# A change to a kernel

A Trainium2 kernel in raw Bass. Each change is traced through the code before it is run; then its result is given, and at the end why.

## The inputs

From the reference program:

~~~python
D_MODEL = 1024
BATCH = 1
SEQ = 1024
DEPTH = 1
DEC_BATCH = 8
DEC_SEQ = 4
PAST_LEN = 8192
PAGE_SIZE = 128
HEAD_DIM = 64
N_HEADS = 8
D_ATTN = N_HEADS * HEAD_DIM
D_CONV = D_MODEL - D_ATTN
CONV_WIDTH = 3
WINDOWS = (128, 512, 2048)
DILATIONS = (1, 4, 16)
MAX_WINDOW = max(WINDOWS)
Q_BLOCK = 128
D_IN = 3 * D_ATTN + 3 * D_CONV
D_FF = -(-8 * D_MODEL // (3 * 256)) * 256
RMS_EPS = 1e-6
ATTN_SCALE = HEAD_DIM ** -0.5
NEG_INF = -1e30
kernel_name = "hymba_longnet_shortconv_step"
_drawn_inputs = setup_inputs
def setup_inputs(seed: int = 0) -> dict:
    key = jax.random.key(seed)
    ks = jax.random.split(key, 16)
    f32 = jnp.float32
    n_buf = min(MAX_WINDOW, PAST_LEN)
    def nrm(k, shape, scale):
        return jax.random.normal(k, shape, f32) * scale
    return {
        'x_prompt': nrm(ks[0], (BATCH, SEQ, D_MODEL), 1.0),
        'x_sample': nrm(ks[1], (DEC_BATCH, DEC_SEQ, D_MODEL), 1.0),
        'state_attn_k': nrm(ks[2], (DEPTH, DEC_BATCH, n_buf, N_HEADS, HEAD_DIM), 1.0),
        'state_attn_v': nrm(ks[3], (DEPTH, DEC_BATCH, n_buf, N_HEADS, HEAD_DIM), 1.0),
        'state_conv': nrm(ks[4], (DEPTH, DEC_BATCH, CONV_WIDTH - 1, D_CONV), 1.0),
        'norm_mix_g': 1.0 + nrm(ks[5], (DEPTH, D_MODEL), 0.01),
        'w_in': nrm(ks[6], (DEPTH, D_MODEL, D_IN), D_MODEL ** -0.5),
        'w_conv': nrm(ks[7], (DEPTH, CONV_WIDTH, D_CONV), CONV_WIDTH ** -0.5),
        'w_out': nrm(ks[8], (DEPTH, D_ATTN + D_CONV, D_MODEL), (D_ATTN + D_CONV) ** -0.5),
        'norm_ffn_g': 1.0 + nrm(ks[9], (DEPTH, D_MODEL), 0.01),
        'w_gate': nrm(ks[10], (DEPTH, D_MODEL, D_FF), D_MODEL ** -0.5),
        'w_up': nrm(ks[11], (DEPTH, D_MODEL, D_FF), D_MODEL ** -0.5),
        'w_down': nrm(ks[12], (DEPTH, D_FF, D_MODEL), D_FF ** -0.5),
        'norm_final_g': 1.0 + nrm(ks[13], (D_MODEL,), 0.01),
    }
def setup_inputs(seed=0):
    import zlib
    import numpy as np
    out = dict(_drawn_inputs(seed))
    spreads = {}
    factors = {'norm_mix_g': 3.827,
     'norm_ffn_g': 39.864,
     'norm_final_g': 30.028,
     'state_attn_k': 2.942,
     'state_attn_v': 3.572}
    for name, (base, spread) in spreads.items():
        noise = np.random.default_rng([zlib.crc32(name.encode()), seed]).standard_normal(out[name].shape)
        drawn = base * np.exp(spread * noise) if base else spread * noise
        out[name] = __import__('jax').numpy.asarray(drawn.astype(out[name].dtype))
    for name, factor in factors.items():
        out[name] = (out[name] * factor).astype(out[name].dtype)
    return out
~~~

## The kernel

This version passes the check below. Parts that the changes do not touch are left out, as marked.

~~~python
from contextlib import ExitStack
import numpy as np
import concourse.bass as bass
from concourse import mybir
F32 = mybir.dt.float32
F32R = mybir.dt.float32r
I32 = mybir.dt.int32
I16 = mybir.dt.int16
ALU = mybir.AluOpType
ACT = mybir.ActivationFunctionType
AX = mybir.AxisListType
P = 128
D = 1024
KT = D // P
# ... lines 15 to 17 left out
TOK = PROMPT + SAMP
# ... lines 19 to 30 left out
QC = TOK // 4
# ... lines 32 to 52 left out
def build(nc, xT, w, gains, taps, conv_state, state_k, state_v, yT, kT, v_out, conv_tail):
    with ExitStack() as ctx:
        def sb(name, shape, dt=F32):
            return ctx.enter_context(nc.sbuf_tensor(name, shape, dt))
        def sem(name):
            return ctx.enter_context(nc.semaphore(name))
        resid = sb("resid", [P, KT * TOK])
        res = resid[:, :].rearrange("p (k t) -> p k t", k=KT)
        ident = sb("ident", [P, P])
        ones = sb("ones", [P, P])
        g_sb = sb("g_sb", [P, 3, KT])
        r_last = sb("r_last", [P, 4, 3])
# ... lines 65 to 147 left out
        sq_part = [region["e"][:, QC * i:QC * i + QC] for i in range(4)]
        ssum_h = [place(("e", 2)), place(("c", 7))]
        wide = [place(at)[:, P * i:P * i + P] for at in (("c", 6), ("b", 15)) for i in range(3)]
# ... lines 151 to 188 left out
        ps = ctx.enter_context(nc.psum_tensor("ps", [P, 8, 512], F32))
# ... lines 190 to 202 left out
        y_out = sem("y_out")
# ... lines 204 to 213 left out
        ss_done = sem("ss_done")
        half_cols, half_spread = sem("half_cols"), sem("half_spread")
        job_done, gate_done = sem("job_done"), sem("gate_done")
        step_done, tile_done = sem("step_done"), sem("tile_done")
        s_scored, s_turned, s_pv, s_chan = sem("s_scored"), sem("s_turned"), sem("s_pv"), sem("s_chan")
        scored, turned, pv_done = sem("scored"), sem("turned"), sem("pv_done")
        sq_done, root, hi_done = sem("sq_done"), sem("root"), sem("hi_done")
        row_copied, val_copied, h_copied, conv_hi = sem("row_copied"), sem("val_copied"), sem("h_copied"), sem("conv_hi")
        s_exped, s_copied = sem("s_exped"), sem("s_copied")
        exped, act_copied, mix_hi, v_kept = sem("exped"), sem("act_copied"), sem("mix_hi"), sem("v_kept")
        h_sq = sem("h_sq")
        half_hi, half_root = sem("half_hi"), sem("half_root")
        p1_kept, u2_kept, p7_kept, silu1, silu2 = (sem(n) for n in ("p1_kept", "u2_kept", "p7_kept", "silu1", "silu2"))
        down_high, last_sq = sem("down_high"), sem("last_sq")
        dve_chain = sem("dve_chain")
        half_mean, half_rec, half_broad = sem("half_mean"), sem("half_rec"), sem("half_broad")
        mean_sq, y_done, last_done = sem("mean_sq"), sem("y_done"), sem("last_done")
        kept, own_put = sem("kept"), sem("own_put")
        c_used, b_used, tail_done = sem("c_used"), sem("b_used"), sem("tail_done")
        s_biased, s_weighed, s_kept, s_mixed = sem("s_biased"), sem("s_weighed"), sem("s_kept"), sem("s_mixed")
        biased, rec_done = sem("biased"), sem("rec_done")
        dve_copied, mixed, mix_lo = sem("dve_copied"), sem("mixed"), sem("mix_lo")
        h_done, h_ss = sem("h_done"), sem("h_ss")
        last_summed, last_mean, last_root, last_rec, last_broad, last_spread = (
            sem(n) for n in ("last_summed", "last_mean", "last_root", "last_rec", "last_broad", "last_spread"))
        t_made, gate1, gate2, up2, hidden1, hidden2, dve_lo = (
# ... lines 240 to 245 stand in the diff
        def half(h):
            return slice(HT * h, HT * (h + 1))
        def quarter(c):
            return slice(QC * c, QC * (c + 1))
        def two_banks(b):
            return ps[:, b:b + 2, 0:QC]
        def slots(pos, n=1):
            return slice(512 * (pos % SLOTS), 512 * (pos % SLOTS) + 512 * n)
        w_hi_row, w_lo_row = (t[:, :, :].rearrange("p r n -> p (r n)") for t in (w_hi, w_lo))
        def raw(what, f):
            return raws[LOAD[what, f] % RAWS]
        def raw_ready(eng, what, f):
            eng.wait_ge(raw_in[LOAD[what, f] % RAWS], 16 * (LOAD[what, f] // RAWS + 1))
        def split_ready(eng, key):
            if key in DVE_LOWS:
                eng.wait_ge(dve_split, DVE_LOWS.index(key) + 1)
            else:
                eng.wait_ge(half_split, LO_NO[key])
        def half_unit(f, product):
            if f == 0:
                return raw("gate" if product == "G" else "up", f)
            g, u = raw("gate", f), raw("up", f)
            return {"P1": g[:, 0:512], "P2": g[:, 512:1024], "P6": t2, "P7": u[:, 0:512], "P5": t1,
                    "P4": g[:, 512:1024], "P3": u[:, 512:1024]}[product]
        def half_slots(f, product):
            return slots(POS[f, product], 1 if f else 2)
# ... lines 272 to 306 left out
        def out_half(product, m):
            n, h = {"P1": (m, 0), "P2": (m, 0), "P6": (m, 1), "P4": (m, 1), "P5": (m + 4, 1), "P7": (m + 4, 1),
                    "P3": (m + 4, 0)}[product]
            return res[:, n, half(h)].rearrange("p (x t) -> p x t", x=2)
# ... lines 311 to 317 left out
        def _(sp):
# ... lines 319 to 323 left out
            sp.dma_start(g_sb[:, :, :], gains).then_inc(x_in[0], 16)
            sp.dma_start(res[:, 0, :], xT[:, 0, :]).then_inc(x_in[0], 16)
            sp.dma_start(w_stage[:, 0, 0:256], w[0][:, 0:256]).then_inc(part_in, 16)
            sp.dma_start(res[:, 1, :], xT[:, 1, :]).then_inc(x_in[1], 16)
            sp.dma_start(w_stage[:, 0, 256:1024], w[0][:, 256:1024]).then_inc(w_in[0], 16)
            for k in range(2, KT):
                sp.dma_start(res[:, k, :], xT[:, k, :]).then_inc(x_in[k], 16)
# ... lines 331 to 418 left out
            sp.dma_start(conv_tail, tail_sb[:, :, :]).then_inc(y_out, 16)
            for k in range(KT):
                sp.dma_start(res[:, k, :], xT[:, k, :]).then_inc(x_in[k], 16)
            for u in range(OUT0 + 3 + STAGE, FFN0):
                unit(u)
            sp.wait_ge(y_out, 16)
# ... lines 425 to 500 left out
            load_down(3)
            split_ready(sp, (FT - 1, "P4"))
            load_down(4)
            load_down(5)
            split_ready(sp, (FT - 1, "P3"))
            load_down(6)
            load_down(7)
            load_hidden("a22", 0)
            sp.wait_ge(gate_done, GATE_NO[FT - 1, "P2"])
            load_hidden("a11", 1)
            sp.wait_ge(gate_done, GATE_NO[FT - 1, "P6"])
            load_hidden("a21", 0)
            load_hidden("a22", 1)
            load_hidden("a21", 1)
            sp.wait_ge(gate_done, GATE_NO[FT - 1, "P5"])
            load_hidden("a11", 2)
            load_hidden("a21", 2)
            for s in range(DOWN_RAWS, DOWN_RAWS + 4):
                load_down(s)
            store_hidden(0, FT - 1)
            store_hidden(1, FT - 1)
            sp.wait_ge(h_out[1][1], 16 * HK)
            load_hidden("a22", 2)
            for s in range(DOWN_RAWS + 4, DOWN_RAWS + 10):
                load_down(s)
            sp.wait_ge(h_out[0][1], 16 * HK)
            for piece in range(3):
# ... lines 528 to 538 stand in the diff
            chain(pool.memset(ident[:, :], 0.0))
            pool.memset(ones[:, :], 1.0).then_inc(made, 1)
            chain(pool.affine_select(out=ident[:, :], in_=ident[:, :], compare_op=ALU.not_equal, fill=1.0,
                                     base=0, pattern=[[-1, P]], channel_multiplier=1))
            def split(u, slot, stage, arrived, released, hi=None, lo=None):
                pool.wait_ge(w_in[stage], arrived)
                if released is not None:
                    pool.wait_ge(job_done, released)
                    pool.tensor_tensor(gate_cell[:, 0:1], ones[:, 0:1], ones[:, 0:1], ALU.mult)
                hi, lo = (w_hi[:, slot, :], w_lo[:, slot, :]) if hi is None else (hi, lo)
                pool.tensor_copy(hi, w_stage[:, stage, :]).then_inc(w_split, 1)
                pool.wait_ge(w_split, 2 * u + 1)
                pool.tensor_tensor(lo, w_stage[:, stage, :], f32(hi), ALU.subtract).then_inc(w_split, 1)
            def straight(u):
                if QK_UNITS < u < CONV0:
                    split(u, None, u % STAGE, 16 * (u // STAGE + 1), None, v_hi[u - QK_UNITS], v_lo[u - QK_UNITS])
                    return
                before = u - 2 * RING if CONV0 <= u < CONV0 + 2 else u - RING
                if u == CONV0 + 2:
                    before = QK_UNITS
                if u in (OUT0 + 3, OUT0 + 4):
                    split(u, None, u % STAGE, 16 * (u // STAGE + 1), None, *late_units[u - OUT0 - 3])
                    return
                if u >= OUT0 + 5:
                    split(u, u - OUT0 - 5, u % STAGE, 16 * (u // STAGE + 1), jobs_through(u - 5))
                    return
                split(u, u % RING, u % STAGE, 16 * (u // STAGE + 1), jobs_through(before) if u >= RING else None)
# ... lines 566 to 592 left out
            def spread_reciprocals(t):
# ... lines 594 to 599 left out
                pool.tensor_copy(recip[t % 4].rearrange("p (h d) -> p h d", h=2),
                                 row_rec[:, x:x + 2].unsqueeze(2).broadcast_to([P, 2, HD])).then_inc(spread, 1)
# ... lines 602 to 625 left out
            def down_lows(s):
                for x, (source, (hi, lo)) in enumerate(((down_words(s), down_weights(s)), (down_source(s), down_moving(s)))):
# ... lines 628 to 646 left out
            def second_hidden(f):
                pool.wait_ge(silu2, f + 1)
                pool.wait_ge(up2, f)
                pool.tensor_tensor(b2, b2, b3, ALU.mult).then_inc(hidden2, 1)
# ... lines 651 to 656 left out
            weight_low(1, "P1")
            weight_low(1, "P2")
            last_weight_sum(1)
            weight_low(1, "P7")
            weight_low(2, "P1")
            weight_low(1, "P4")
            weight_low(1, "P6")
            weight_low(1, "P3")
            second_hidden(1)
            last_weight_sum(2)
            weight_low(2, "P5")
            weight_low(2, "P4")
            weight_low(2, "P3")
            for f in range(2, FT):
                if f > 2:
                    weight_low(f, "P3")
                if f == FT - 1:
                    for step in range(POOL_STEPS - 1):
                        down_lows(step)
                    second_hidden(f)
                    down_lows(POOL_STEPS - 1)
                else:
                    weight_low(f + 1, "P1")
                    weight_sums(f + 1)
                    weight_low(f + 1, "P2")
                    last_weight_sum(f + 1)
                    for product in ("P6", "P7", "P5"):
# ... lines 684 to 689 stand in the diff
                pe.wait_ge(w_split, 2 * u + 2)
            def three_pass(out, unit_slot, k, wcols, rhs_hi, rhs_lo, first, last):
                hi, lo = w_hi[:, unit_slot, wcols], w_lo[:, unit_slot, wcols]
                pe.matmul(out, hi, rhs_hi, start=first, stop=False)
                pe.matmul(out, hi, rhs_lo, start=False, stop=False)
                return pe.matmul(out, lo, rhs_hi, start=False, stop=last)
            def tile_job(bank, c, slot):
                for k in range(KT):
                    mm = three_pass(ps[:, bank, 0:CH], slot, k, slice(P * k, P * k + P),
                                    act_hi[:, k, cols(c)], act_lo[:, k, cols(c)], k == 0, k == KT - 1)
                mm.then_inc(job_done, 1)
            pe.wait_ge(made, 1)
            pe.wait_ge(part_split, 2)
            for k in range(KT):
                if k == 2:
                    unit_ready(0)
                pe.wait_ge(raw_lo, k + 1)
                for c in range(NC):
                    mm = three_pass(ps[:, IN_BANK + c, 0:CH], 0, k, slice(P * k, P * k + P),
                                    act_hi[:, k, cols(c)], act_lo[:, k, cols(c)], k == 0, k == KT - 1)
                    if k == KT - 1:
                        mm.then_inc(job_done, 1)
            def first_sum(c):
                if c < 2:
                    pe.wait_ge(sq_added, KT - 1)
                else:
                    pe.wait_ge(mean_sq, 1)
                pe.matmul(ps[:, c % 2, 0:CH], ones[:, :], ssum[:, cols(c)], start=True, stop=True).then_inc(ss_done, 1)
            def column_sums():
                pe.wait_ge(mean_sq, 2)
                for tt in range(VT):
                    m = P if tt < VT - 1 else SAMP
                    mm = pe.matmul(ps[0:m, 1, tt:tt + 1], ssum[:, P * tt:P * tt + m], ones[:, 0:1], start=True, stop=True)
# ... lines 723 to 747 left out
            def sample_turn(b):
                first, own = SAMP * (1 - b), KEYS * b
                pe.wait_ge(s_exped, b + 1)
                for i in range(KBLK):
                    mm = pe.transpose(ps[:, i // 4, P * (i % 4):P * (i % 4) + P],
                                      s_row[:, first + P * i:first + P * i + P], ident[:, :])
                pe.transpose(ps[0:SAMP, 1, 384:512], s_row[:, own:own + SAMP], ident[:, :]).then_inc(s_turned, 1)
# ... lines 755 to 794 left out
            def scores(t):
# ... lines 796 to 804 left out
                for x, half in enumerate(sorted(score_halves(t))):
# ... lines 806 to 811 left out
            def turn(t, second=(False, True), heads=(0, 1, 2)):
                for f in range(fills_through(t - 1), fills_through(t)):
# ... lines 814 to 819 left out
                    if h == 2:
                        u = t // 2 - 1
                        pe.wait_ge(spread, 2 * u + 2)
                        for x in range(2):
                            mm = pe.transpose(ps[:, 4 + f % 3, P * x:P * x + P], recip[(2 * u + x) % 4], ident[:, :])
# ... lines 825 to 827 left out
                    for k in range(nk):
                        mm = pe.transpose(ps[:, 4 + f % 3, P * k:P * k + P],
                                          prow(t, h)[:, P * (k0 + k):P * (k0 + k) + P], ident[:, :])
# ... lines 831 to 851 left out
            def out_job(j):
# ... lines 853 to 863 left out
                out = ps[:, j % OUT_BANKS, 0:QC]
                for i, k in enumerate((4, 5, 6, 7, 0, 1, 2, 3)):
# ... lines 866 to 868 left out
                    wk, tk = slice(P * k, P * k + P), quarter(c)
# ... lines 870 to 948 left out
            def last_columns(q):
# ... lines 950 to 952 left out
                for i, o in enumerate(HALF_TILES):
                    at = QC * (q % 2) + o
                    mm = pe.matmul(ps[:, COLUMN_BANK[q], i:i + 1], ssum_h[q // 2][:, at:at + P], ones[:, 0:1],
                                   start=True, stop=True)
                mm.then_inc(last_summed, 1)
            def keep_busy(times):
                pe.wait_ge(last_mean, 2)
                for _ in range(times):
                    pe.matmul(ps[:, 0, 0:P], ones[:, :], ones[:, :], start=True, stop=True)
            def final_columns():
                pe.wait_ge(last_ss, 21)
                for i, o in enumerate(HALF_TILES):
                    pe.matmul(ps[:, 1 + 2 * i, 0:1], ssum_h[1][:, QC + o:QC + o + P], ones[:, 0:1], start=True, stop=False)
                keep_busy(2)
                pe.wait_ge(last_sq, 24)
                for i, o in enumerate(HALF_TILES):
                    mm = pe.matmul(ps[:, 1 + 2 * i, 0:1], sq_part[3][:, o:o + P], ones[:, 0:1], start=False, stop=True)
                mm.then_inc(last_summed, 1)
                keep_busy(7)
            def last_rows(q):
                pe.wait_ge(last_broad, 3 * q + 3)
                if q == 1:
                    pe.wait_ge(down_put, TILES[6] + 3)
                for i, o in enumerate(HALF_TILES):
                    mm = pe.transpose(ps[:, ROW_BANK[q], o:o + P], wide[3 * (q % 2) + i], ident[:, :])
                mm.then_inc(last_spread, 1)
            def half_columns(h):
                pe.wait_ge(h_ss, HALF_END[h])
                for x in range(2):
                    for i, o in enumerate(HALF_TILES):
                        at = HT * h + QC * x + o
                        mm = pe.matmul(ps[:, 4, 3 * x + i:3 * x + i + 1], ssum_o[:, at:at + P], ones[:, 0:1],
                                       start=True, stop=True)
                mm.then_inc(half_cols, 1)
            def half_rows(h):
                pe.wait_ge(half_broad, 6 * h + 6)
                for x in range(2):
                    for i, o in enumerate(HALF_TILES):
                        mm = pe.transpose(ps[:, RSTD_BANK[h] + x, o:o + P], wide_h[:, 3 * x + i, :], ident[:, :])
# ... lines 992 to 998 left out
            def plain_job(product):
# ... lines 1000 to 1012 left out
                for x in range(2):
                    out, tk = ps[:, bank + x, 0:QC], slice(QC * x, QC * x + QC)
# ... lines 1015 to 1027 left out
            def gate_job(f, product):
# ... lines 1029 to 1060 left out
                for x in range(2):
                    out, tk = ps[:, bank + x, 0:QC], slice(QC * x, QC * x + QC)
# ... lines 1063 to 1070 left out
            def bank_free(i, m):
# ... lines 1072 to 1081 left out
                if DOWN_PRODUCTS[i] == "P7" and m == 0:
                    pe.wait_ge(last_done, KT)
            def down_tile(s, m, x):
# ... lines 1085 to 1087 left out
                out, wk, tk = ps[:, 2 * m + x, 0:QC], slice(P * m, P * m + P), slice(QC * x, QC * x + QC)
# ... lines 1089 to 1122 left out
                down_product(i)
            first_pass(4)
            for k in range(HK):
                for m in range(4):
                    mm = down_tile(4 * HK + k, m, 1)
                    if k == HK - 1:
                        mm.then_inc(tile_done, 1)
                if k < HK - 1:
                    mm.then_inc(step_done, 1)
                if k == 3:
                    last_columns(0)
                if k == 6:
                    last_rows(0)
            down_product(5)
            first_pass(6)
            for m in range(4):
                for k in range(HK):
                    mm = down_tile(6 * HK + k, m, 1)
                    if (m, k) == (0, 3):
                        last_columns(1)
                    if (m, k) == (0, 8):
                        last_columns(2)
                    if (m, k) == (1, 6):
                        last_rows(2)
                mm.then_inc(tile_done, 1)
                if m == 0:
# ... lines 1149 to 1154 stand in the diff
                return act.activation(out, in_, ACT.Copy)
            def take_root(c):
                act.wait_ge(mean_sq, c + 1)
                act.activation(r_in[:, cols(c)], r_in[:, cols(c)], ACT.Sqrt).then_inc(root, 1)
            def combo_high(which, y, k, made):
                act.wait_ge(y_done, made)
                copy(which[0][:, k, :], y[:, k, :]).then_inc(hi_done, 1)
            def raw_high(k):
                act.wait_ge(x_in[k], 16 if k else 32)
                act.activation(act_hi[:, k, :], res[:, k, :], ACT.Copy, scale=g_sb[:, 0, k:k + 1]).then_inc(raw_hi, 1)
            def raw_square(k):
                if k >= 3:
                    act.wait_ge(sq_added, k - 2)
                act.activation(sq[k % 2] if k else ssum, res[:, k, :], ACT.Square).then_inc(sq_done, 1)
            for k in range(KT):
                raw_high(k)
            raw_square(0)
            act.wait_ge(w_in[1], 16)
            act.wait_ge(w_split, 2)
            copy(w_hi[:, 1, :], w_stage[:, 1, :]).then_inc(w_split, 1)
            for k in range(1, KT):
                raw_square(k)
            for c in range(NC):
                take_root(c)
            act.wait_ge(col_mean, 1)
            act.activation(r_col[:, :], r_col[:, :], ACT.Sqrt).then_inc(col_root, 1)
            act.wait_ge(col_rec, 1)
# ... lines 1182 to 1198 left out
            def sample_turned(b):
# ... lines 1200 to 1202 left out
                copy(s_turn[:, 0:4, :], ps[:, 0, :].rearrange("p (i r) -> p i r", i=4)).then_inc(s_copied, 1)
                copy(s_turn[:, 4:7, :], ps[:, 1, 0:384].rearrange("p (i r) -> p i r", i=3)).then_inc(s_copied, 1)
                copy(s_turn[0:SAMP, 7, :], ps[0:SAMP, 1, 384:512]).then_inc(s_copied, 1)
            def conv_high(p):
                act.wait_ge(b_used, NC * p + NC)
                copy(pair_hi[:, p, :], acc_c).then_inc(conv_hi, 1)
# ... lines 1209 to 1220 left out
            def turned_copies(t, sums):
                for f in range(fills_through(t - 1), fills_through(t)):
                    if copies(f)[0] == 0 and (FILLS[f][1] == 2) == sums:
# ... lines 1224 to 1229 left out
                        copy(*fill_tiles(f)).then_inc(act_copied, 1)
            def mixed_high(u):
                g, q = u // 4, 256 * (u % 4)
                act.wait_ge(mixed, u + 1)
                copy(act_hi[:, g, q:q + 256], o_mixed[u % 2]).then_inc(mix_hi, 1)
# ... lines 1235 to 1250 left out
            def square(j):
# ... lines 1252 to 1258 left out
                act.activation(ps[:, 5, 0:QC], res[:, n, quarter(c)], ACT.Square).then_inc(h_sq, 1)
            def bank_of(f):
                return 6 if f % 2 else 2
            def keep_p1(f):
# ... lines 1263 to 1265 left out
                copy(b1[f % 2], two_banks(bank_of(f))).then_inc(p1_kept, 1)
            def keep_u2(f):
                act.wait_ge(gate_done, GATE_NO[f, "P6"])
                act.wait_ge(h_out[1][(f - 1) % 2], 16 * ((f - 1) // 2 + 1))
                copy(b2, two_banks(bank_of(f))).then_inc(u2_kept, 1)
            def keep_p7(f):
# ... lines 1272 to 1274 left out
                copy(b3, two_banks(0)).then_inc(p7_kept, 1)
# ... lines 1276 to 1290 left out
            def weight_high(f, product):
# ... lines 1292 to 1298 left out
                copy(w_hi_row[:, half_slots(f, product)], half_unit(f, product)).then_inc(half_hi, 1)
            def down_highs(s):
# ... lines 1301 to 1315 left out
                copy(down_weights(s)[0], down_words(s)).then_inc(down_high, 1)
# ... lines 1317 to 1320 left out
                copy(down_moving(s)[0], down_source(s)).then_inc(down_high, 1)
# ... lines 1322 to 1324 left out
            def half_wide(h):
# ... lines 1326 to 1328 left out
                for i in range(3):
                    act.activation(wide_h[:, i, :], ones[:, :], ACT.Copy, scale=r_half[:, h, i:i + 1]).then_inc(half_broad, 1)
# ... lines 1331 to 1410 left out
            down_highs(0)
            down_highs(1)
            keep_p7(FT - 1)
            down_highs(2)
            down_highs(3)
            silu_second(FT - 1)
            down_highs(4)
            down_highs(5)
            def late_square(h, m):
                act.wait_ge(down_put, (TILES[4] - 4, TILES[6] - 4)[h] + m + 1)
                if h == 0 and m == 0:
                    for i in range(2):
                        act.wait_ge(h_out[0][i], 16 * HK)
                        act.wait_ge(h_out[1][i], 16 * HK)
                if m == 3:
                    act.wait_ge(last_ss, 11 * h + 1)
                elif h:
                    act.wait_ge(last_ss, 11)
                act.activation(sq_half[m % 2] if m else ssum_h[h], res[:, 4 + m, half(h)], ACT.Square).then_inc(last_sq, 1)
            def part_square(q, m):
                act.wait_ge(down_put, PART_PUT[q] + m + 1)
                act.wait_ge(last_ss, 11 * (q // 2) + 3 + (m + 1 if q % 2 else 0))
                act.activation(sq_part[m], res[:, m, quarter(q)], ACT.Square).then_inc(last_sq, 1)
            def last_roots(q):
                act.wait_ge(last_mean, q + 1)
                act.activation(r_last[:, q, :], r_last[:, q, :], ACT.Sqrt).then_inc(last_root, 1)
            def last_wide(q):
# ... lines 1438 to 1444 stand in the diff
                down_highs(step)
                for h, m in LATE_BEHIND.get(step, []):
                    late_square(h, m)
                if step == 48:
                    act.activation(r_last[:, 3, 0:1], ones[:, 0:1], ACT.Sqrt)
                if step == 49:
                    for m in range(4):
                        part_square(0, m)
                for m in PARTS_BEHIND.get(step, []):
                    part_square(1, m)
                if step == 57:
                    last_roots(0)
                if step == 58:
                    last_wide(0)
            for m in range(4):
                part_square(2, m)
            last_roots(1)
            last_wide(1)
            part_square(3, 0)
            last_roots(2)
            last_wide(2)
            for m in range(1, 4):
# ... lines 1467 to 1472 stand in the diff
            def count_steps(out, age, age_n, n_i, a, b, scale):
                yield chain(dve.tensor_scalar(n_i, age_n, 3, None, ALU.bitwise_and))
                yield chain(dve.tensor_scalar(b, n_i, 0.0, None, ALU.is_equal))
                yield chain(dve.scalar_tensor_tensor(a, age, 512.0, b, ALU.is_le, ALU.mult))
                yield chain(dve.scalar_tensor_tensor(a, age, 128.0, a, ALU.is_le, ALU.add))
                yield chain(dve.tensor_scalar(n_i, age_n, 15, None, ALU.bitwise_and))
                yield chain(dve.tensor_scalar(b, n_i, 0.0, None, ALU.is_equal))
                yield chain(dve.scalar_tensor_tensor(b, age, 2048.0, b, ALU.is_le, ALU.mult))
                yield chain(dve.tensor_tensor(a, a, b, ALU.add))
                yield chain(dve.scalar_tensor_tensor(a, age, 0.0, a, ALU.is_ge, ALU.mult))
                yield chain(dve.tensor_scalar(b, a, 0.0, MASKED * scale, ALU.is_equal, ALU.mult))
                yield chain(dve.tensor_scalar(out, a, 2.0, LN2 * scale, ALU.is_equal, ALU.mult))
                yield chain(dve.tensor_tensor(out, out, b, ALU.add))
                yield chain(dve.tensor_scalar(b, a, 3.0, LN3 * scale, ALU.is_equal, ALU.mult))
                yield chain(dve.tensor_tensor(out, out, b, ALU.add))
            def row_constants():
                chain(dve.tensor_scalar(row_i[:, 1:2], row_i[:, 0:1], 3, None, ALU.arith_shift_right))
                chain(dve.tensor_scalar(row_i[:, 2:3], row_i[:, 1:2], 3, None, ALU.bitwise_and))
                chain(dve.tensor_scalar(row_i[:, 3:4], row_i[:, 0:1], 7, None, ALU.bitwise_and))
                chain(dve.tensor_copy(row_f[:, 1:4], row_i[:, 1:4]))
                chain(dve.tensor_scalar(slope_i[:, :], row_f[:, 3:4], -2.0 ** 23, 129 * 2.0 ** 23, ALU.mult, ALU.add))
                chain(dve.tensor_scalar(slope_n[:, :], slope_i[:, :].bitcast(F32), -1.0, None, ALU.mult))
                chain(dve.tensor_scalar(head_mask[:, :, :], head_i, row_f[:, 3:4], None, ALU.is_equal))
                chain(dve.tensor_scalar(sel_t[:, :], col_i[:, :], row_f[:, 1:2], None, ALU.is_equal))
            def key_steps():
                token, turn = row_f[:, 1:2], row_f[:, 2:3]
                own = key_age.rearrange("p (n k) -> p n k", k=SAMP)[:, 0:30:29, :]
# ... lines 1500 to 1503 left out
                yield chain(dve.scalar_tensor_tensor(own, own, 1.0, ok, ALU.add, ALU.mult))
# ... lines 1505 to 1507 left out
                yield chain(dve.scalar_tensor_tensor(key_bias, key_age, slope_n[:, 0:1], key_bias, ALU.mult, ALU.add))
# ... lines 1509 to 1512 left out
            def mean_square(c):
                dve.wait_ge(ss_done, c + 1)
                dve.tensor_scalar(r_in[:, cols(c)], ps[:, c % 2, 0:CH], 1.0 / D, EPS, ALU.mult, ALU.add).then_inc(mean_sq, 1)
            def half_means(h):
                dve.wait_ge(half_cols, h + 1)
                dve.tensor_scalar(r_half[:, h, :], ps[:, 4, 0:6], 1.0 / D, EPS, ALU.mult, ALU.add).then_inc(half_mean, 1)
            def half_reciprocals(h):
# ... lines 1520 to 1524 left out
                for i in range(3, 6):
                    dve.tensor_scalar(wide_h[:, i, :], ones[:, :], r_half[:, h, i:i + 1], None, ALU.mult).then_inc(half_broad, 1)
            def normal(out, k, kk, h):
                dve.wait_ge(half_spread, h + 1)
                dve.scalar_tensor_tensor(out[:, k, :].rearrange("p (x t) -> p x t", x=2),
                                         res[:, kk, half(h)].rearrange("p (x t) -> p x t", x=2), g_sb[:, 1, kk:kk + 1],
                                         two_banks(RSTD_BANK[h]), ALU.mult, ALU.mult).then_inc(y_done, 1)
# ... lines 1532 to 1537 left out
            def raw_low(k):
                dve.wait_ge(raw_hi, k + 1)
                dve.scalar_tensor_tensor(act_lo[:, k, :], res[:, k, :], g_sb[:, 0, k:k + 1], f32(act_hi[:, k, :]),
                                         ALU.mult, ALU.subtract).then_inc(raw_lo, 1)
# ... lines 1542 to 1549 left out
            def column_rstd():
                dve.wait_ge(col_root, 1)
                dve.reciprocal(r_col[:, :], r_col[:, :]).then_inc(col_rec, 1)
                chain(dve.tensor_tensor(r_in2, r_in, r_in, ALU.mult))
# ... lines 1554 to 1563 left out
            def put_own(m):
# ... lines 1565 to 1567 left out
                dve.tensor_copy(k_ring[m % 2][:, :, KEYS * b:KEYS * b + SAMP],
                                k_s[:, hp, :].unsqueeze(1).broadcast_to([P, 4, SAMP])).then_inc(own_put, 1)
            def row_out(j):
# ... lines 1571 to 1573 left out
                dve.tensor_tensor(out32[:, j % OUT_RING, :], ps[:, IN_BANK + j % 6, 0:CH], r_in[:, cols(QK_ORDER[j][1])],
                                  ALU.mult).then_inc(row_copied, 1)
# ... lines 1576 to 1578 left out
            dve.tensor_scalar(r_col[:, 0:VT - 1], ps[:, 1, 0:VT - 1], 1.0 / D, EPS, ALU.mult, ALU.add)
            dve.tensor_scalar(r_col[0:SAMP, VT - 1:VT], ps[0:SAMP, 1, VT - 1:VT], 1.0 / D, EPS, ALU.mult, ALU.add
# ... lines 1581 to 1631 left out
            def sample_weighed(b):
# ... lines 1633 to 1635 left out
                dve.scalar_tensor_tensor(o_b, ps[:, 2, :], s_rec[:, b:b + 1],
                                         head_mask[:, :, :].rearrange("p h d -> p (h d)"), ALU.mult,
                                         ALU.mult).then_inc(s_weighed, 1)
# ... lines 1639 to 1642 left out
            def conv_gated(p):
                for c in range(NC):
                    cj = 9 * p + c
                    dve.wait_ge(job_done, QK_JOBS + V_JOBS + cj + 1)
                    dve.tensor_tensor(h_c[:, cols(c)], ps[:, conv_bank(cj), 0:CH], r_in2[:, cols(c)],
                                      ALU.mult).then_inc(h_copied, 1)
                for c in range(NC):
# ... lines 1650 to 1653 left out
                    if c < NC - 1:
                        dve.tensor_tensor(u_c[:, 2 + CH * c:2 + CH * c + CH], gate, h_c[:, cols(c)],
                                          ALU.mult).then_inc(c_used, 1)
                    else:
                        n = CH - SAMP
                        chain(dve.tensor_tensor(u_c[:, 2 + CH * c:2 + PROMPT], gate[:, 0:n], h_c[:, CH * c:PROMPT], ALU.mult))
                        dve.tensor_tensor(u_s[:, :, 2:6], gate[:, n:CH].rearrange("p (b t) -> p b t", b=NB),
                                          h_c[:, PROMPT:].rearrange("p (b t) -> p b t", b=NB),
                                          ALU.mult).then_inc(c_used, 1)
                chain(dve.tensor_copy(u_s[:, :, 0:2], cst_sb[:, p, :, :]))
                dve.wait_ge(c_used, NC * p + NC)
            def conv_taps(p):
# ... lines 1666 to 1668 left out
                for k in range(3):
                    w_k = taps_sb[:, p, k:k + 1]
                    for acc, u in ((acc_c[:, 0:PROMPT], u_c[:, k:k + PROMPT]), (acc_s, u_s[:, :, k:k + NT])):
                        if k == 0:
                            chain(dve.tensor_scalar(acc, u, w_k, None, ALU.mult))
                        else:
                            chain(dve.scalar_tensor_tensor(acc, u, w_k, acc, ALU.mult, ALU.add))
                chain(dve.tensor_tensor(acc_c, acc_c, r_in, ALU.mult))
# ... lines 1677 to 1679 left out
            def conv_out(p, c):
                cj = 9 * p + 2 * NC + c
                dve.wait_ge(job_done, QK_JOBS + V_JOBS + cj + 1)
                dve.tensor_tensor(acc_c[:, cols(c)], ps[:, conv_bank(cj), 0:CH], acc_c[:, cols(c)],
                                  ALU.mult).then_inc(b_used, 1)
            def head_bias(g, h):
                chain(dve.scalar_tensor_tensor(bias_h[h][g % 2], age_i[:, :], -8.0 * SLOPE[2 * g + h], count8,
                                               ALU.mult, ALU.add))
# ... lines 1688 to 1706 left out
            def mixed_out(u):
                dve.wait_ge(pv_done, u + 1)
                dve.wait_ge(act_copied, copies(rec_fill(u))[1])
                dve.tensor_tensor(o_mixed[u % 2], ps[:, 7, 0:256], o_mixed[u % 2], ALU.mult).then_inc(mixed, 1)
# ... lines 1711 to 1775 left out
            def add_product(j):
# ... lines 1777 to 1779 left out
                dve.tensor_tensor(res[:, n, quarter(c)], ps[:, j % OUT_BANKS, 0:QC], res[:, n, quarter(c)],
                                  ALU.add).then_inc(h_done, 1)
            def add_squares(j):
                n, c = OUT_ORDER[j]
                dve.wait_ge(h_sq, j + 1)
                if n == 0:
                    dve.tensor_copy(ssum_o[:, quarter(c)], ps[:, 5, 0:QC]).then_inc(h_ss, 1)
                else:
                    dve.wait_ge(h_ss, OUT_ORDER.index((n - 1, c)) + 1)
                    dve.tensor_tensor(ssum_o[:, quarter(c)], ps[:, 5, 0:QC], ssum_o[:, quarter(c)], ALU.add
# ... lines 1790 to 1802 left out
            def first_hidden(f):
                dve.wait_ge(gate_done, GATE_NO[f, "P3" if f else "U1"])
                dve.wait_ge(silu1, f + 1)
                dve.tensor_tensor(b1[f % 2], two_banks(6 if f % 2 else 2), b1[f % 2], ALU.mult).then_inc(hidden1, 1)
            def plain_hidden():
                dve.wait_ge(gate_done, GATE_NO[0, "U2"])
                dve.wait_ge(silu2, 1)
                dve.tensor_tensor(b2, two_banks(2), b2, ALU.mult).then_inc(hidden2, 1)
# ... lines 1811 to 1857 left out
            def down_lows(s):
                for x, (source, (hi, lo)) in enumerate(((down_words(s), down_weights(s)), (down_source(s), down_moving(s)))):
                    dve.wait_ge(down_high, 2 * AT[s] + x + 1)
                    dve.tensor_tensor(lo, source, f32(hi), ALU.subtract).then_inc(down_low, 1)
            def put_down(i, m):
                dve.wait_ge(tile_done, TILES[i] + m + 1)
                out = out_half(DOWN_PRODUCTS[i], m)
                dve.tensor_tensor(out, two_banks(2 * m), out, ALU.add).then_inc(down_put, 1)
            def put_part(q, m):
                dve.wait_ge(tile_done, PART_PUT[q] + m + 1)
                out = res[:, m, quarter(q)]
                dve.tensor_tensor(out, ps[:, 2 * m + q % 2, 0:QC], out, ALU.add).then_inc(down_put, 1)
            def add_late_square(h, m):
                dve.wait_ge(last_sq, 12 * h + m + 1)
                if m > 1:
                    dve.wait_ge(last_ss, 11 * h + m - 1)
                dve.tensor_tensor(ssum_h[h], ssum_h[h], sq_half[m % 2], ALU.add).then_inc(last_ss, 1)
            def add_part_square(q, m):
                h = q // 2
                dve.wait_ge(last_sq, 12 * h + 4 + 4 * (q % 2) + m + 1)
                dve.wait_ge(last_ss, 11 * h + 3 + 4 * (q % 2) + m)
                at = ssum_h[h][:, QC * (q % 2):QC * (q % 2) + QC]
                dve.tensor_tensor(at, at, sq_part[m], ALU.add).then_inc(last_ss, 1)
            def last_means(q):
                dve.wait_ge(last_summed, q + 1)
                sums = ps[:, 1:6:2, 0] if q == 3 else ps[:, COLUMN_BANK[q], 0:3]
                dve.tensor_scalar(r_last[:, q, :], sums, 1.0 / D, EPS, ALU.mult, ALU.add).then_inc(last_mean, 1)
            def last_reciprocals(q):
                dve.wait_ge(last_root, q + 1)
                dve.reciprocal(r_last[:, q, :], r_last[:, q, :]).then_inc(last_rec, 1)
# ... lines 1888 to 1894 stand in the diff
                    dve.scalar_tensor_tensor(res[:, k, quarter(q)], res[:, k, quarter(q)], g_sb[:, 2, k:k + 1],
                                             ps[:, ROW_BANK[q], 0:QC], ALU.mult, ALU.mult).then_inc(last_done, 1)
            for j in range(COLUMNS_BEHIND + 1):
                add_product(j)
                add_squares(j)
            half_means(0)
            half_reciprocals(0)
            for j in range(COLUMNS_BEHIND + 1, ROWS_BEHIND + 1):
                add_product(j)
                add_squares(j)
            for y, a, first in ((y11, A11, 0), (y12, A12, 4)):
                normal(y, 0, first, 0)
                normal(y, 1, first + 1, 0)
                combo_low(first, y, a, 0)
                normal(y, 2, first + 2, 0)
                combo_low(first, y, a, 1)
                normal(y, 3, first + 3, 0)
                combo_low(first, y, a, 2)
                combo_low(first, y, a, 3)
                if first == 0:
                    add_product(ROWS_BEHIND + 1)
                    add_squares(ROWS_BEHIND + 1)
            for j in range(ROWS_BEHIND + 2, OUT_JOBS):
                add_product(j)
                add_squares(j)
            half_means(1)
# ... lines 1921 to 1989 left out
            for n in range(POOL_STEPS + HK, DOWN_STEPS):
# ... lines 1991 to 2008 left out
                if step == 57:
                    last_means(0)
                if step == 58:
                    last_reciprocals(0)
                if step == 60:
                    last_normals(0, range(KT))
                    for m in range(4):
                        put_part(1, m)
            for m in range(4):
                put_part(2, m)
            for m in range(4):
                add_part_square(2, m)
            last_means(1)
            last_reciprocals(1)
            put_part(3, 0)
            last_means(2)
            last_normals(1, range(2))
            last_reciprocals(2)
            last_normals(1, range(2, KT))
            add_part_square(3, 0)
            last_normals(2, range(4))
            put_part(3, 1)
            add_part_square(3, 1)
            last_normals(2, range(4, KT))
            put_part(3, 2)
            add_part_square(3, 2)
# ... lines 2035 to 2041 stand in the diff
    def __call__(self, ins):
        ins.then_inc(self.sem, 1)
        self.n += 1
        self.eng.wait_ge(self.sem, self.base + self.n)
    def loop(self, it, per, turns):
        self.base, self.per, self.turns = it * per, per, turns
        return self.n
    def end(self, start):
        assert self.n - start == self.per, (self.n - start, self.per)
        self.base, self.n = 0, start + self.per * self.turns
QK_ORDER = [(n, c) for n in range(QK_UNITS) for c in range(NC)]
OUT_ORDER = [(n, c) for c in range(4) for n in (0, 1)] + [(2, c) for c in range(4)] + [
    (n, c) for h in range(2) for n in range(3, OUT_UNITS) for c in (2 * h, 2 * h + 1)]
OUT_JOBS = len(OUT_ORDER)
HALF_END = [max(j for j, (n, c) in enumerate(OUT_ORDER) if c // 2 == h) + 1 for h in range(2)]
COLUMNS_BEHIND, ROWS_BEHIND = HALF_END[0] + 1, HALF_END[0] + 3
RSTD_BANK = [6, 0]
HALF_TILES = [0, P, QC - P]
CONV_RING = 5
OUT_RING = 4
IN_BANK = 2
STEPS = 4 * KT
FIRST_KEYS_BEHIND = [1, 2]
SCORES_BEHIND = [0, 1, 4, 7]
LATE_SCORES_BEHIND = [4, 4, 9, 12]
VALUES_BEHIND = [3, 5, 7, 9, 10, 11, 13]
LATE_VALUES_BEHIND = [19, 20, 21, 22, 23, 25, 26]
# ... lines 2069 to 2075 left out
LOAD = {what: i for i, what in enumerate(LOADS)}
# ... lines 2077 to 2079 left out
def lay_out():
    pos, splits = 0, []
    for i, what in enumerate(ORDER):
# ... lines 2083 to 2095 left out
    HI_NO.update({key: i + 1 for i, key in enumerate(splits)})
    LO_NO.update({key: i + 1 for i, key in enumerate(k for k in splits if k not in DVE_LOWS)})
# ... lines 2098 to 2121 left out
RING_NO = {x: r for r, x in enumerate(RING_STEPS)}
def step_order():
    out = []
    for i, product in enumerate(DOWN_PRODUCTS):
# ... lines 2126 to 2131 left out
AT = {x: n for n, x in enumerate(STEP_ORDER)}
# ... lines 2133 to 2136 left out
COLUMN_BANK, ROW_BANK = [0, 0, 2], [2, 4, 6, 2]
# ... lines 2138 to 2195 left out
def weight_units(w_in, w_out, w_gate, w_up, w_down):
    def tile(w, c):
        return w[:, c:c + P].reshape(KT, P, P).transpose(1, 0, 2).reshape(P, 1024)
    def wide(w, c, quarter):
        return w[256 * quarter:256 * quarter + 256, c:c + 512].reshape(2, P, 512).transpose(1, 0, 2).reshape(P, 1024)
    units = [tile(w_in, P * n) for n in range(8)]
    units += [wide(w_in, 2 * DA, quarter) for quarter in range(4)]
# ... lines 2203 to 2212 left out
def kernel(x_prompt, x_sample, state_attn_k, state_attn_v, state_conv, norm_mix_g, w_in, w_conv, w_out,
# ... lines 2214 to 2229 left out
    outs = {"yT": (P, KT, TOK), "kT": (4, P, TOK), "v": (TOK, DA), "conv_tail": (P, 4, 18)}
# ... lines 2231 to 2244 left out
~~~

## The check

Each version is built for the chip and then run in the instruction-level simulator with its race detector on. The run must end, and the outputs must be finite and agree with the reference within bounds. A version can fail by a data race, a semaphore race, a deadlock, NaN or inf, wrong values, a read of memory that it has not written, or a refusal by the build. The simulator fills memory that was never written with NaN and refuses most reads of bytes that still belong to an earlier tile.

## Change 1, to the kernel above

~~~diff
--- before.py
+++ after.py
@@ -240,6 +240,7 @@
             sem(n) for n in ("t_made", "gate1", "gate2", "up2", "hidden1", "hidden2", "dve_lo"))
         w_sums, act_sums, down_low, down_put = sem("w_sums"), sem("act_sums"), sem("down_low"), sem("down_put")
         last_ss = sem("last_ss")
+        row_moved, last_scaled, pool_done = sem("row_moved"), sem("last_scaled"), sem("pool_done")
         block = ctx.enter_context(nc.Block())
         def cols(c):
             return slice(CH * c, CH * (c + 1))
@@ -528,11 +529,19 @@
                 load_hidden("a12", piece)
             for s in range(DOWN_RAWS + 10, DOWN_STEPS):
                 load_down(s)
-            for q in range(4):
+            for q in range(3):
                 for k in range(KT):
                     sp.wait_ge(last_done, KT * q + k + 1)
                     sp.dma_start(yT[:, k, quarter(q)], res[:, k, quarter(q)]).then_inc(y_out, 16)
-            sp.wait_ge(y_out, 16 * (4 * KT + 1))
+            for k in (0, 1, 6, 2, 3, 7):
+                if k > 5:
+                    sp.wait_ge(pool_done, k - 5)
+                else:
+                    sp.wait_ge(last_done, 3 * KT + k + 1)
+                sp.dma_start(yT[:, k, quarter(3)], res[:, k, quarter(3)]).then_inc(y_out, 16)
+            sp.wait_ge(last_done, 3 * KT + 5)
+            sp.dma_start(yT[:, 4:6, quarter(3)], res[:, 4:6, quarter(3)]).then_inc(y_out, 16)
+            sp.wait_ge(y_out, 16 * 4 * KT)
         @block.gpsimd
         def _(pool):
             chain = Chain(pool, pool_chain)
@@ -684,6 +693,14 @@
                         weight_low(f + 1, product)
                     second_hidden(f)
                     weight_low(f + 1, "P4")
+            pool.wait_ge(last_sq, 16)
+            for k in range(4, KT):
+                pool.tensor_scalar(res[:, k, quarter(3)], res[:, k, quarter(3)], g_sb[:, 2, k:k + 1], None, ALU.mult
+                                   ).then_inc(last_scaled, 1)
+            pool.wait_ge(row_moved, 1)
+            for k in (6, 7):
+                pool.wait_ge(last_scaled, k - 3)
+                pool.tensor_tensor(res[:, k, quarter(3)], res[:, k, quarter(3)], sq_part[0], ALU.mult).then_inc(pool_done, 1)
         @block.tensor
         def _(pe):
             def unit_ready(u):
@@ -1149,6 +1166,9 @@
                     last_rows(1)
             final_columns()
             last_rows(3)
+            for i, o in enumerate(HALF_TILES):
+                mm = pe.transpose(ps[:, 4, o:o + P], wide[3 + i], ident[:, :])
+            mm.then_inc(last_spread, 1)
         @block.scalar
         def _(act):
             def copy(out, in_):
@@ -1438,7 +1458,7 @@
                 act.wait_ge(last_rec, q + 1)
                 if q > 1:
                     act.wait_ge(last_spread, q - 1)
-                for i in range(2 if q == 3 else 3):
+                for i in range(1 if q == 3 else 3):
                     act.activation(wide[3 * (q % 2) + i], ones[:, :], ACT.Copy, scale=r_last[:, q, i:i + 1]).then_inc(last_broad, 1)
             for n in range(SLOTS, DOWN_STEPS):
                 step = STEP_ORDER[n]
@@ -1467,6 +1487,8 @@
                 part_square(3, m)
             last_roots(3)
             last_wide(3)
+            act.wait_ge(last_spread, 5)
+            copy(sq_part[0], ps[:, 4, 0:QC]).then_inc(row_moved, 1)
         @block.vector
         def _(dve):
             chain = Chain(dve, dve_chain)
@@ -1888,7 +1910,8 @@
                 if q == 3:
                     dve.wait_ge(last_rec, 4)
                     dve.wait_ge(last_spread, 2)
-                    dve.tensor_scalar(wide[5], ones[:, :], r_last[:, 3, 2:3], None, ALU.mult).then_inc(last_broad, 1)
+                    for i in (1, 2):
+                        dve.tensor_scalar(wide[3 + i], ones[:, :], r_last[:, 3, i:i + 1], None, ALU.mult).then_inc(last_broad, 1)
             def last_normals(q, ks):
                 dve.wait_ge(last_spread, q + 1)
                 for k in ks:
@@ -2035,7 +2058,11 @@
             put_part(3, 3)
             last_means(3)
             last_reciprocals(3)
-            last_normals(3, range(KT))
+            last_normals(3, range(4))
+            dve.wait_ge(last_scaled, 2)
+            pair = res[:, 4:6, quarter(3)]
+            dve.tensor_tensor(pair, ps[:, ROW_BANK[3], 0:QC].unsqueeze(1).broadcast_to([P, 2, QC]), pair, ALU.mult
+                              ).then_inc(last_done, 1)
 class Chain:
     def __init__(self, eng, sem):
         self.eng, self.sem, self.base, self.n = eng, sem, 0, 0
~~~

### Trace

1. The hunks in order.
 - Three new semaphores: `row_moved`, `last_scaled`, `pool_done`.
 - SP: the `q` loop covers 0..2. Quarter 3 goes out as k = 0, 1, 6, 2, 3, 7, then 4:6 in one DMA. The final `y_out` wait becomes 16*4*KT.
 - Pool: scales `res[:, 4..7, quarter(3)]` by `g_sb[:, 2, k]`, then multiplies k = 6, 7 by `sq_part[0]`.
 - PE: after `last_rows(3)`, three transposes of `wide[3..5]` into bank 4, and one `last_spread`.
 - ACT: `last_wide(3)` makes only `wide[3]`. Later it copies bank 4 into `sq_part[0]`.
 - DVE: makes `wide[4]` and `wide[5]`. The last normals cover k = 0..3, and one instruction covers the pair 4:6.

2. Output counts. KT = 8, TOK = 1056, QC = 264. `y_out` receives one `conv_tail`, 24 stores for q = 0..2, six singles and one pair, 32 DMAs in all. The wait is 16*32 = 512 = 16*4*KT, so every increment is needed. Columns k = 0..7 of quarter 3 are each stored once.

3. SP waits. `last_done` reaches 24 after q = 2, then 25..28 for k = 0..3, and 29 for the pair. SP waits 25, 26, `pool_done` 1, 27, 28, `pool_done` 2, then 3*8+5 = 29. Nothing on DVE or Pool waits for SP here, so blocking on k = 6 before k = 2 cannot close a cycle.

4. `last_broad`. q = 3 used to receive two from ACT and one from DVE; now it receives one and two. `last_rows(3)` waits 3*3+3 = 12, the total. Could a DVE increment satisfy the wait for 9 belonging to q = 2? DVE needs `last_rec` 4, hence `last_root` 4, `last_mean` 4 and `last_summed` 4. PE gives the last in `final_columns()`, after `last_rows(2)` has already passed its wait for 9. It cannot.

5. `wide[4]` and `wide[5]` overwritten by DVE: the last readers are the transposes of `last_rows(1)`, whose increment is the second of `last_spread`. `dve.wait_ge(last_spread, 2)` stands before the loop over (1, 2). The value read is `r_last[:, 3, i:i+1]`, finished under `dve.wait_ge(last_rec, 4)`. `wide[3]` keeps ACT's wait for q-1 = 2.

6. Bank 4. `last_rows(1)` put the q = 1 rows there (ROW_BANK = [2, 4, 6, 2]), and `last_normals(1, ...)` reads them on DVE. Is that read over when the new transposes write? The last such read is `last_normals(1, range(2, KT))`, ahead in DVE's queue of the instructions that raise `last_broad` for q = 3. VectorE is strict FIFO by the Trainium skill's TensorE page, and each increment fires when its instruction completes. PE has waited for all 12 before the new transposes.
 Other users of bank 4: `down_tile(..., 1)` in product 6 writes banks 1, 3, 5, 7. `final_columns` writes 1, 3, 5. `keep_busy` writes 0. The first-pass data in bank 4 was taken by `put_part(2, 2)`, covered by `pe.wait_ge(down_put, TILES[6] + 3)` in `last_rows(1)`.

7. Collisions while these run. DVE's normals of q = 3 read bank 2, PE writes bank 4, and ACT reads bank 4 only after `last_spread` 5. Increments are 1, 2, 3, 4 for rows 0, 1, 2, 3 and 5 for the new group, all from PE in order. DVE's wait for 4 means `last_rows(3)` is finished; a fifth arriving early changes nothing. DVE and ACT never share a bank here.

8. Contents of bank 4. HALF_TILES are 0, 128, 136. The transposes cover 0..127, 128..255 and 136..263, so all 264 columns are written. The overlap 136..255 is rewritten by a later transpose with the same per-token values. The copy of 0:QC meets no unwritten word.

9. `sq_part[0]` as destination. ACT wrote it in `part_square(3, 0)`, and DVE read it in `add_part_square(3, 0)`. Is that read over? `last_ss` runs 11, then 14 after late squares, 18 after q = 2, then 19, 20, 21 for q = 3, m = 0..2. `final_columns` waited for 21, and `last_spread` 5 follows. PE's own square operand is `sq_part[3]`, a different slice (792..1055). Pool reads under `row_moved` 1.

10. Pool's early scaling. `last_sq` gets 12 in half 0 (4+4+4), then the late squares of half 1 give 13..16, matching `12 * h + m + 1`. So 16 means ACT has finished reading `res[:, 4..7, half(1)]`. Could a later add still land there? `late_square(1, m)` waits for `TILES[6] - 4 + m + 1`, the puts of product 5. What remains is product 6, and its `put_part(2, m)` and `put_part(3, m)` write `res[:, m, ...]` with m = 0..3 only. Squares were taken before the scale, so the RMS sum is untouched. No later reader expects unscaled k = 4..7 in quarter 3, because the normals of q = 3 now stop at range(4). DVE's q = 2 normals touch another quarter.

11. Scaled data consumers. `last_scaled` is 1..4 for k = 4..7. DVE waits 2 before the pair; Pool waits 3 and 4 for k = 6 and 7. Both products give res*g*r, the old formula. `g_sb` was loaded long before through `x_in[0]`, which ACT awaited in `raw_high(0)` and which reaches Pool through the chain behind `last_sq`.

12. Operand legality. Pool's operands are all SBUF; PSUM reaches it only by way of ACT's copy. The pair instruction has one PSUM input, step 0 over 2 by 264, beside one SBUF input of shape [P, 2, 264], and it writes SBUF. It reads within one bank. ACT's copy writes fp32 SBUF; the declaration of `region["e"]` is left out, but the slices already serve as matmul operands beside `ones`.

13. Waits for a cycle: Pool's scaling depends on ACT squares, and Pool's multiply depends on ACT's copy, which depends on PE, which depends on ACT's `wide[3]` and DVE's two. ACT issues `last_wide(3)` before waiting for `last_spread` 5, and DVE makes its tiles before waiting for Pool. Pool's earlier duties precede the new block, so it withholds nothing. The semaphore total cannot be formed, since lines 190 to 213 are in part left out; growth is three.

14. Weighing: counts, contents and orders agree. The riskiest new access is PE's rewrite of bank 4, closed by `last_broad` 12 following the q = 1 normals on DVE. Next is Pool's in-place scale, closed by `pool.wait_ge(last_sq, 16)`. The forecast is that the version passes; residual doubt lies in the unseen lines.

Verdict before the run: it passes the check (chance of passing: 89 in 100).

### Result

The version passed the check. It also gave the right result on a Trainium2 chip.

## Why change 1 passed

A near version failed with a data race:

~~~text
PsumBankConflict: PSUM bank conflict (core 0): Activation READ(ps) and the earlier DVE READ(ps) both use PSUM bank 2, partitions 0-31, and nothing orders them: the earlier instruction is DVE instruction #980 and engine Activation is only synchronized with DVE instructions through #975.
Prior Instruction I-15679 : DVE TensorTensor wait:S[last_scaled]>=2 out=[dt.float32@resid_set+5016:[[8448, 128], [1056, 2], [1, 264]]] in=[dt.float32@ps_set+1024:[[4096, 128], [0, 2], [1, 264]], dt.float32@resid_set+5016:[[8448, 128], [1056, 2], [1, 264]]] op=AluOpType.mult  update:S[last_done]++1
[cut]
~~~

From that version to this one:

~~~diff
--- before.py
+++ after.py
@@ -1167,4 +1167,7 @@
             final_columns()
             last_rows(3)
+            for i, o in enumerate(HALF_TILES):
+                mm = pe.transpose(ps[:, 4, o:o + P], wide[3 + i], ident[:, :])
+            mm.then_inc(last_spread, 1)
         @block.scalar
         def _(act):
@@ -1485,6 +1488,6 @@
             last_roots(3)
             last_wide(3)
-            act.wait_ge(last_spread, 4)
-            copy(sq_part[0], ps[:, ROW_BANK[3], 0:QC]).then_inc(row_moved, 1)
+            act.wait_ge(last_spread, 5)
+            copy(sq_part[0], ps[:, 4, 0:QC]).then_inc(row_moved, 1)
         @block.vector
         def _(dve):
~~~

The place most easily broken is ACT's copy of the reciprocal rows to SBUF for Pool, made while DVE multiplies by the same rows.

In the near version ACT waited for `last_spread` 4 and read `ps[:, ROW_BANK[3], 0:QC]`. `ROW_BANK[3]` is 2, and DVE's normals of q = 3, released by the same count, read that bank too. The message names ACT's read and DVE #980, the pair multiply, in bank 2. ACT was synchronized with DVE only through #975.

The deciding rule is in the message and in the Trainium skill's PSUM page: two engines may not be in one bank and quadrant at once, two reads included.

Here PE writes the rows a second time, `pe.transpose(ps[:, 4, o:o + P], wide[3 + i], ident[:, :])`, and ACT reads `ps[:, 4, 0:QC]` after `last_spread` 5. DVE stays in bank 2.

Bank 4 held the q = 1 rows. DVE's last read of them, `last_normals(1, range(2, KT))`, precedes on its queue the making of `wide[4]` and `wide[5]`. Those two and ACT's `wide[3]` bring `last_broad` from 9 to 12, for which PE waits in `last_rows(3)`. So neither PE's write nor ACT's copy meets a DVE read in bank 4.

The trace in hindsight. The forecast was right. Step 7 decided it, with step 6: DVE's q = 3 normals use bank 2, ACT's copy uses bank 4, and DVE's earlier bank 4 reads are ordered by `last_broad` 12. The recounts hold: 32 stores give 512 on `y_out`, `last_done` ends at 29, `last_broad` at 12, `last_spread` at 5, and 16 on `last_sq` covers the late squares of half 1. Step 6's claim about `put_part(2, 2)` and step 10's about product 5 rested on `PART_PUT` and `TILES`, which are left out. The pass in the detector settles the bank order and the in-place scaling in this run. It also settles the unseen semaphore total and the type of `region["e"]`, as far as the build accepts them.

To carry over. When a second engine is given its own copy of a PSUM result, check that no other engine may be in that bank then, even only to read. If the copy uses another bank, trace that bank's last reader to the new write.
